# A change to a kernel

A Trainium2 kernel in Tile. Each change is traced through the code before it is run; then its result is given, and at the end why.

## The inputs

From the reference program:

~~~python
D_MODEL = 1024
BATCH = 1
SEQ = 1024
DEPTH = 1
DEC_BATCH = 1
DEC_SEQ = 64
PAST_LEN = 512
CHUNK = 64
LEFT_CHUNKS = 8
BAND = 512
N_HEADS_SB = 8
N_HEADS_CB = 8
HEAD_DIM = 64
WIDTH_SB = 512
WIDTH_CB = 512
REL_CLIP = 128
Q_BLOCK = 128
EPS = 1e-6
NEG_INF = -1e30
ATTN_SCALE = 0.125
IN_COLS = 6144
SPLIT_POINTS = (512, 1024, 1536, 2048, 2560, 3072, 3584, 4096, 5120)
kernel_name = "hybrid_stickbreak_chunkband_stream_step"
_drawn_inputs = setup_inputs
def setup_inputs(seed: int = 0) -> dict:
    key = jax.random.key(seed)
    ks = jax.random.split(key, 14)
    f = jnp.float32
    r = min(BAND, PAST_LEN)
    def nrm(k, shape, scale):
        return jax.random.normal(k, shape, f) * scale
    return {
        "x_prompt": nrm(ks[0], (BATCH, SEQ, D_MODEL), 1.0),
        "x_sample": nrm(ks[1], (DEC_BATCH, DEC_SEQ, D_MODEL), 1.0),
        "cache_sb_k": nrm(ks[2], (DEPTH, DEC_BATCH, PAST_LEN, N_HEADS_SB, HEAD_DIM), 1.0),
        "cache_sb_v": nrm(ks[3], (DEPTH, DEC_BATCH, PAST_LEN, N_HEADS_SB, HEAD_DIM), 1.0),
        "cache_cb_k": nrm(ks[4], (DEPTH, DEC_BATCH, r, N_HEADS_CB, HEAD_DIM), 1.0),
        "cache_cb_v": nrm(ks[5], (DEPTH, DEC_BATCH, r, N_HEADS_CB, HEAD_DIM), 1.0),
        "norm_w": 1.0 + nrm(ks[6], (DEPTH, D_MODEL), 0.05),
        "w_in": nrm(ks[7], (DEPTH, D_MODEL, IN_COLS), D_MODEL ** -0.5),
        "q_norm_w": 1.0 + nrm(ks[8], (DEPTH, HEAD_DIM), 0.05),
        "k_norm_w": 1.0 + nrm(ks[9], (DEPTH, HEAD_DIM), 0.05),
        "rel_bias": nrm(ks[10], (DEPTH, N_HEADS_CB, 2 * REL_CLIP + 1), 0.5),
        "w_proj_sb": nrm(ks[11], (DEPTH, WIDTH_SB, D_MODEL), WIDTH_SB ** -0.5),
        "w_proj_cb": nrm(ks[12], (DEPTH, WIDTH_CB, D_MODEL), WIDTH_CB ** -0.5),
        "w_out": nrm(ks[13], (DEPTH, D_MODEL, D_MODEL), D_MODEL ** -0.5),
    }
def setup_inputs(seed=0):
    import zlib
    import numpy as np
    out = dict(_drawn_inputs(seed))
    spreads = {}
    factors = {'cache_sb_k': 4.589, 'cache_cb_k': 3.275, 'q_norm_w': 8.0, 'rel_bias': 4.11}
    for name, (base, spread) in spreads.items():
        noise = np.random.default_rng([zlib.crc32(name.encode()), seed]).standard_normal(out[name].shape)
        drawn = base * np.exp(spread * noise) if base else spread * noise
        out[name] = jnp.asarray(drawn.astype(out[name].dtype))
    for name, factor in factors.items():
        out[name] = (out[name] * factor).astype(out[name].dtype)
    return out
~~~

## The kernel

This version passes the check below. Parts that the changes do not touch are left out, as marked.

~~~python
from contextlib import ExitStack
import concourse.bass as bass
import concourse.tile as tile
from concourse import mybir
from concourse._compat import with_exitstack
from concourse.masks import make_identity
F32 = mybir.dt.float32
F32R = mybir.dt.float32r
AF = mybir.ActivationFunctionType
OP = mybir.AluOpType
AX = mybir.AxisListType
PS = bass.MemoryType.PSUM
DR = bass.MemoryType.DRAM
D = 1024
KT = 8
NP = 1024
NS = 64
T = NP + NS
NT = 9
PAST = 512
NPAIR = 4
EPS = 1e-6
BIG = 1e30
CH = [(0, 384), (384, 768), (768, 1088)]
HF = T // 2
XC = [(0, 256), (256, HF)]
@with_exitstack
def hybrid_step_kernel(ctx: ExitStack, tc: tile.TileContext, x_prompt, x_sample, c_sbk, c_sbv, c_cbk, c_cbv,
# ... lines 29 to 31 left out
    V, A, G, TE, SP = nc.vector, nc.scalar, nc.gpsimd, nc.tensor, nc.sync
# ... lines 33 to 36 left out
    c_sbk, c_sbv, c_cbk, c_cbv = (a[0, 0].rearrange("t h d -> t (h d)") for a in (c_sbk, c_sbv, c_cbk, c_cbv))
# ... lines 38 to 41 left out
    def rdma(out, in_):
        out, in_ = (a if isinstance(a, bass.AP) else a[:] for a in (out, in_))
        SP.dma_start(out.bitcast(F32), in_.bitcast(F32))
    def rows(t):
        return 128 if t < 8 else NS
    def tok(prompt, sample, t):
        return prompt[t * 128:(t + 1) * 128] if t < 8 else sample[:, :]
    def xc(t):
        return t * 128 if t < 4 else HF + (t - 4) * 128
    def pieces(a, b):
        out = []
        for c0, c1, n0 in ((0, 512, 0), (512, HF, NP), (HF, HF + 512, 512), (HF + 512, T, NP + 32)):
            x, y = max(a, c0), min(b, c1)
            if x < y:
                out.append((x - a, n0 + x - c0, y - x))
        return out
    dram = ctx.enter_context(tc.tile_pool(name="dram", bufs=1, space=DR))
    d_sbv = dram.tile([T, 512], F32, name="d_sbv")
    d_cbv = dram.tile([T, 512], F32, name="d_cbv")
    d_qT = {b: [dram.tile([128, 2, T], F32R, name=f"d_q{b}T{p}") for p in range(NPAIR)] for b in ("sb", "cb")}
    d_kT = {b: [dram.tile([128, 2, T], F32R, name=f"d_k{b}T{p}") for p in range(NPAIR)] for b in ("sb", "cb")}
    d_cT = {b: [dram.tile([128, 2, PAST], F32R, name=f"d_c{b}T{p}") for p in range(NPAIR)] for b in ("sb", "cb")}
    d_z = {b: [dram.tile([128, T], F32, name=f"d_z{b}{p}") for p in range(NPAIR)] for b in ("sb", "cb")}
    d_g = {b: [dram.tile([128, T], F32, name=f"d_g{b}{u}") for u in range(KT)] for b in ("sb", "cb")}
    d_o = {b: [dram.tile([128, T], F32, name=f"d_o{b}{p}") for p in range(NPAIR)] for b in ("sb", "cb")}
    d_rb = [dram.tile([128, 768], F32, name=f"d_rb{h}") for h in range(8)]
    consts = ctx.enter_context(tc.tile_pool(name="consts", bufs=1))
    def pad(pool, n):
        pool.tile([128, n // 4], F32, name=f"pad{n}", bufs=1)
    pad(consts, 96)
    ident = consts.tile([128, 128], F32, name="ident")
    make_identity(nc, ident)
    pad(consts, 64)
    wpool = ctx.enter_context(tc.tile_pool(name="wp", bufs=2))
    class Weights:
        def __init__(self):
            self.src, self.raw, self.sp = {}, {}, {}
        def load(self, key, pool, src, shape, extra="", nx=1):
            raw = pool.tile(shape, F32, name="wraw" + extra, bufs=nx if extra else 2)
            SP.dma_start(raw, src)
            self.raw[key] = (raw, pool, shape, extra)
        def hi(self, key):
            raw, pool, shape, extra = self.raw[key]
            h = pool.tile(shape, F32R, name="whi" + extra, bufs=2)
            A.activation(h, raw, AF.Copy)
            self.sp[key] = (h, None)
        def lo(self, key, eng=None):
            raw, pool, shape, extra = self.raw.pop(key)
            h = self.sp[key][0]
            l = pool.tile(shape, F32R, name="wlo" + extra, bufs=2)
            (eng or G).tensor_tensor(out=l, in0=raw, in1=h[:].bitcast(F32), op=OP.subtract)
            self.sp[key] = (h, l)
        def split(self, key, eng=None):
            self.hi(key)
            self.lo(key, eng)
    W = Weights()
    def load_unit(j):
        c = units[j][1]
        W.load(("u", j), wpool, w_in[:, c:c + 128].rearrange("(k p) n -> p k n", p=128), [128, KT, 128])
    xpool = ctx.enter_context(tc.tile_pool(name="xn", bufs=1, side="right"))
    x0 = xpool.tile([128, 4, T], F32R, name="xa")
    xm = xpool.tile([128, 2, 4, T], F32R, name="xm")
    x3 = xpool.tile([128, 4, T], F32R, name="xb")
    xhl = [[x0[:], xm[:, 0]], [xm[:, 1], x3[:]]]
    def xk(s, k):
        return xhl[s][k // 4][:, k % 4]
# ... lines 108 to 113 left out
    units = [("ev_act", 5120 + 128 * j, (AF.Copy, d_g["cb"][j])) for j in range(KT)]
    def put_t(dst, src):
        A.activation(dst[0], src, AF.Copy)
        V.tensor_tensor(out=dst[1], in0=src, in1=dst[0].bitcast(F32), op=OP.subtract)
    def make_t(tm, pool):
        x = lambda s, h, k, c: xhl[s][h][:, k, c * HF:(c + 1) * HF].bitcast(F32)
        def put(n, k, src):
            put_t([tm[n][s][:, k] for s in range(2)], src)
        def sub(a, b, k):
            d = pool.tile([128, HF], F32, name="d")
            V.tensor_tensor(out=d, in0=x(0, *a[:1], k, a[1]), in1=x(0, *b[:1], k, b[1]), op=OP.subtract)
            V.tensor_tensor(out=d, in0=d, in1=x(1, *a[:1], k, a[1]), op=OP.add)
            V.tensor_tensor(out=d, in0=d, in1=x(1, *b[:1], k, b[1]), op=OP.subtract)
            return d
        def less(h, c, d, k):
            e = pool.tile([128, HF], F32, name="d")
            V.tensor_tensor(out=e, in0=x(0, h, k, c), in1=d, op=OP.subtract)
            V.tensor_tensor(out=e, in0=e, in1=x(1, h, k, c), op=OP.add)
            return e
        def sums_of(k):
            d = sub((0, 1), (0, 0), k)
            yield 0, k, d
            d = less(1, 1, d, k)
            yield 1, k, d
            yield 3, k, less(1, 0, d, k)
            yield 2, k, sub((1, 1), (0, 1), k)
        held = None
# ... lines 141 to 147 left out
    psF = ctx.enter_context(tc.tile_pool(name="af", bufs=2, space=PS))
    with ExitStack() as ph:
        sx = ExitStack()
        natx = sx.enter_context(tc.tile_pool(name="natx", bufs=2))
        pn = ph.enter_context(tc.tile_pool(name="pn", bufs=2, side="right"))
        p1x = ExitStack()
        p1 = p1x.enter_context(tc.tile_pool(name="p1", bufs=2))
        psA = ph.enter_context(tc.tile_pool(name="p1acc", bufs=1, space=PS))
        psT = ph.enter_context(tc.tile_pool(name="p1tr", bufs=2, space=PS))
        psK = ph.enter_context(tc.tile_pool(name="p1k", bufs=1, space=PS))
        TO = [8] + list(range(8))
        NB = [1024, 2560, 2816, 2048, 2304, 1280, 3072, 3328]
        nb = len(NB)
        xts, xns, hl, cks = {}, {}, {}, {}
        def load_x(t):
            xt = p1.tile([128, D], F32, name="xt", bufs=4)
            SP.dma_start(xt[:rows(t)], tok(x_prompt, x_sample, t))
            xts[t] = xt
        def load_nat(i, h):
            W.load((i, h), wpool if h == 0 else natx,
                   w_in[h * 512:(h + 1) * 512, NB[i]:NB[i] + 256].rearrange("(k p) n -> p k n", p=128),
                   [128, 4, 256], "" if h == 0 else "x")
        load_x(8)
        nw = p1.tile([128, D], F32, name="nw", bufs=1)
# ... lines 172 to 177 left out
        half = pn.tile([128, 8], F32, name="half", bufs=1)
        G.memset(half, -0.5)
        wqk = pn.tile([128, 2, 64], F32, name="wqk", bufs=1)
        rbs = {}
        def load_rb():
            rbs[0] = p1.tile([128, 8, 257], F32, name="ck", bufs=1)
            SP.dma_start(rbs[0], rel_bias[0:1].to_broadcast([128, 8, 257]))
        def make_rb(h):
            rb = rbs[0]
            rx = p1.tile([128, 768], F32, name="rx", bufs=3)
            V.tensor_scalar(rx[:, 0:512], rb[:, h, 256:257].to_broadcast([128, 512]), -1.0, None, op0=OP.mult)
            V.tensor_scalar(rx[:, 512:768], rb[:, h, 255::-1], -1.0, None, op0=OP.mult)
            SP.dma_start(d_rb[h], rx)
        def rsqrt(dst, src, scale, n):
            G.tensor_scalar(dst, src, scale, EPS, op0=OP.mult, op1=OP.add)
            G.tensor_tensor(out=dst, in0=dst, in1=half[:src.shape[0], :n], op=OP.pow)
        rst = {}
        def prep_s(t):
            r = rows(t)
            sq = p1.tile([128, D], F32, name="sq", bufs=1)
            ms = p1.tile([128, 1], F32, name="ms", bufs=4)
            rst[t] = p1.tile([128, 1], F32, name="rs", bufs=4)
            A.activation(sq[:r], xts[t][:r], AF.Square, accum_out=ms[:r])
            rsqrt(rst[t][:r], ms[:r], 1.0 / D, 1)
        def prep_a(t):
            r = rows(t)
            xt = xts.pop(t)
            xn = p1.tile([128, D], F32, name="xn", bufs=2)
            for c in (slice(0, 512), slice(512, D)):
                V.scalar_tensor_tensor(xn[:r, c], xt[:r, c], rst[t][:r], nw[:r, c], op0=OP.mult, op1=OP.mult)
            xns[t] = xn
        xs = pn.tile([128, KT, 128], F32R, name="xs", bufs=1)
        def prep_b(t):
            r = rows(t)
            xn = xns.pop(t)
            for hf in range(2):
                pt = psT.tile([128, 4, 128], F32, name="pt")
# ... lines 215 to 225 left out
        def fold(pool, ps):
            n = ps.shape[-1]
            lo = pool.tile([64, 256], F32, name="fl", bufs=1)
            A.activation(lo[:, :n], ps[64:128], AF.Copy)
            V.tensor_tensor(out=lo[:, :n], in0=ps[0:64], in1=lo[:, :n], op=OP.add)
            return lo
        def evac_nat(i, t, ps):
# ... lines 233 to 238 left out
            if grp in (2, 6):
                v = pn.tile([128, 256], F32, name="vst", bufs=3)
# ... lines 241 to 250 left out
            sq = p1.tile([128, 256], F32, name="sqn")
            ms = p1.tile([128, 4], F32, name="msn")
            rs = p1.tile([128, 4], F32, name="rsn", bufs=3)
            qn = p1.tile([128, 4, 64], F32, name="qn", bufs=5)
# ... lines 255 to 272 left out
        def post_nat(i, t, qn):
# ... lines 274 to 277 left out
            if t in (8, 4):
                hl[0] = p1.tile([128, 2, 2, 576], F32R, name="hl", bufs=3)
            h = hl[0]
            pt = psK.tile([128, 2, 128], F32, name="pk")
# ... lines 282 to 294 left out
        def cache_load(b):
            src = c_sbk if b == "sb" else c_cbk
            ck = p1.tile([128, 4, 512], F32, name="ck", bufs=1)
            SP.dma_start(ck, src.rearrange("(t p) c -> p t c", p=128))
            cks[b] = ck
        def cache_pair(b, p):
            pt = psK.tile([128, 4, 128], F32, name="pc")
            for t in range(4):
                TE.transpose(pt[:, t], cks[b][:, t, p * 128:(p + 1) * 128], ident)
            h = p1.tile([128, 2, 512], F32R, name="hc", bufs=1)
            A.activation(h[:, 0], pt[:].rearrange("p t c -> p (t c)"), AF.Copy)
            V.tensor_tensor(out=h[:, 1], in0=pt[:].rearrange("p t c -> p (t c)"), in1=h[:, 0].bitcast(F32),
                            op=OP.subtract)
            rdma(d_cT[b][p], h)
        raws, blk, sums = {}, {}, {}
        def load_raw(n):
            if n >= 2 * len(pairs):
                if n == 2 * len(pairs):
                    load_unit(0)
                return
            i, h = divmod(n, 2)
            c = pairs[i][1]
            own = n % 3 == 2
            raws[n] = (natx if own else wpool).tile([128, 4, 256], F32, name="wrawx" if own else "wraw",
                                                    bufs=1 if own else 2)
            SP.dma_start(raws[n], w_in[h * 512:(h + 1) * 512, c:c + 256].rearrange("(k p) n -> p k n", p=128))
        def presum(n):
# ... lines 322 to 326 left out
            def total(x, y, op):
                d = ws.tile([128, 4, 128], F32, name="ws")
                V.tensor_tensor(out=d, in0=x, in1=y, op=op)
                return d[:]
# ... lines 331 to 338 left out
        def prep(n):
            i, s = divmod(n, 7)
            if i >= len(pairs):
                return
            a, b = slice(0, 128), slice(128, 256)
            r1, r2 = raws[2 * i], raws[2 * i + 1] if s else None
            if s == 0:
                src = r1[:, :, a]
            elif s == 3:
                src = r2[:, :, a]
            elif s == 5:
                src = r2[:, :, b]
            else:
                src = sums[{1: 2, 2: 1, 4: 3, 6: 4}[s]]
            shape = [128, 2, 4, 128]
            if s in (2, 3, 4):
                t = natx.tile(shape, F32R, name="wlox" if s == 3 else "whix", bufs=2)
            else:
                t = wpool.tile(shape, F32R, name="whi" if s in (0, 5) else "wlo", bufs=2)
            A.activation(t[:, 0], src, AF.Copy)
            G.tensor_tensor(out=t[:, 1], in0=src, in1=t[:, 0].bitcast(F32), op=OP.subtract)
            blk[n] = t
            if s == 6:
                load_raw(2 * i + 4)
# ... lines 363 to 373 left out
        for i in range(nb):
            for ti, t in enumerate(TO):
                r = rows(t)
                last = (i, ti) >= (nb - 1, NT - 3)
                ps = (psA if ti % 3 == 2 and not last else psF).tile([128, 512], F32, name="acc")[:, :256]
# ... lines 379 to 425 left out
                if i >= 5 and p1x is not None and not pend and not raw1 and ti >= 3:
                    p1x.close()
                    p1x = None
                    tp = sx.enter_context(tc.tile_pool(name="tp", bufs=1))
                    pad(tp, 64)
                    tms = [[tp.tile([128, 4, HF], F32R, name=f"t{n}{s}") for s in "hl"] for n in range(4)]
                    ws = sx.enter_context(tc.tile_pool(name="ws", bufs=3))
                    tq = ph.enter_context(tc.tile_pool(name="tq", bufs=3))
# ... lines 434 to 463 left out
    with ExitStack() as ph:
        up = ph.enter_context(tc.tile_pool(name="a2u", bufs=3, side="right"))
        psB = ph.enter_context(tc.tile_pool(name="a2p", bufs=1, space=PS))
        LEAD, HB = 5, 4
        later = []
        def soon(n, f):
            later.append([n, f])
        def step():
            for e in later[:]:
                e[0] -= 1
                if e[0] < 0:
                    later.remove(e)
                    e[1]()
        def stores(pair, half, c, src, dst):
            a, b = XC[c]
            for o, n0, n in pieces(half * HF + a, half * HF + b):
                pair(dst[..., n0:n0 + n], src[..., o:o + n])
        def emit(i, w, half, c, src, ps):
# ... lines 482 to 484 left out
            if kind in ("sig", "silu"):
                sg = up.tile([128, 2, 288], F32R, name="hl", bufs=HB)[:, 0].bitcast(F32)
# ... lines 487 to 491 left out
            h = up.tile([128, 2, 288], F32R, name="hl", bufs=HB)
# ... lines 493 to 500 left out
            if ps:
                kf = up.tile([128, 288], F32, name="kf", bufs=2)
                V.tensor_copy(kf[:, :n], src[:, :n])
            def out():
                pt = psF.tile([128, 512], F32, name="acc")
                ko = up.tile([128, 2, 128], F32, name="ko", bufs=4)
# ... lines 507 to 509 left out
                if c == 1:
                    TE.transpose(pt[:32, 256:384], kf[:, 256:288], ident)
                    kos = up.tile([32, 128], F32, name="kos", bufs=2)
                    A.activation(kos, pt[:32, 256:384], AF.Copy)
                    SP.dma_start(o_sbk_s[32 * half:32 * half + 32, cols], kos)
                A.activation(ko[:, :2], pt[:, :256].rearrange("p (t c) -> p t c", c=128), AF.Copy)
                a = half * 512 + c * 256
                SP.dma_start(o_sbk_p[a:a + 256, cols].rearrange("(t q) c -> q t c", q=128), ko[:, :2])
            soon(2 if (w, half) == (0, 1) else 1, out)
        load_raw(2)
        for n in range(2, LEAD):
            prep(n)
            presum(n + 1)
        presum(LEAD)
        right = [lambda s: xhl[s][0][:, :, 0:HF], lambda s: tms[1][s], lambda s: tms[0][s],
                 lambda s: xhl[s][1][:, :, 0:HF], lambda s: tms[2][s], lambda s: tms[3][s],
                 lambda s: xhl[s][1][:, :, HF:T]]
        BANK = "1231223"
        for i in range(len(pairs)):
            bank, s1, u2, u3 = {}, {}, {}, {}
            for s in range(7):
                n = 7 * i + s
                prep(n + LEAD)
                presum(n + LEAD + 1)
                if n + LEAD == 7 * len(pairs) + 2:
                    W.split(("u", 0))
                if n + LEAD == 7 * len(pairs) + 1:
                    load_unit(1)
                step()
                w = blk.pop(n)
                for c, (a, b) in enumerate(XC):
                    m = b - a
                    if s < 3:
                        bank[BANK[s], c] = psB.tile([128, 512], F32, name=f"b{BANK[s]}{c}")
# ... lines 544 to 548 left out
                    if s == 0:
                        s1[c] = up.tile([128, 288], F32, name="s1")
                        A.activation(s1[c][:, :m], ps[:, :m], AF.Copy)
                    elif s in (1, 4):
                        u = up.tile([128, 288], F32, name="u2" if s == 1 else "u3")
# ... lines 554 to 572 left out
    ak = att.enter_context(tc.tile_pool(name="ak", bufs=2))
    pad(ak, 64)
    am = att.enter_context(tc.tile_pool(name="am", bufs=2))
    pad(am, 64)
    psZ = att.enter_context(tc.tile_pool(name="az", bufs=3, space=PS))
    psT = att.enter_context(tc.tile_pool(name="at", bufs=2, space=PS))
    psO = att.enter_context(tc.tile_pool(name="ao", bufs=1, space=PS))
    ab = att.enter_context(tc.tile_pool(name="ab", bufs=1))
    sbx = ExitStack()
    ax = sbx.enter_context(tc.tile_pool(name="axs", bufs=2))
    imp = ax.tile([128, NP], F32, name="imp", bufs=1)
    G.memset(imp[:, 0:896], 0.0)
    V.tensor_copy(imp[:, 896:1024], ident)
    ims = ax.tile([128, 576], F32, name="ims", bufs=1)
    G.memset(ims[:, 0:512], 0.0)
    for h in (slice(0, 64), slice(64, 128)):
        V.tensor_copy(ims[h, 512:576], ident[h, h])
    deferred = []
    def flush(every=False):
        todo = deferred[:]
        deferred.clear()
        for n, f in todo:
            if n <= 0 or every:
                f()
            else:
                deferred.append((n - 1, f))
    def store_later(dst, src):
        deferred.append((0, lambda: SP.dma_start(dst, src)))
    def place_k(dst, src, o0, o1, a, b):
        for hd in range(2):
            for m in range(2):
                rdma(dst[m * 64:m * 64 + 64, hd, a:b], src[hd * 64:hd * 64 + 64, m, o0:o1])
    def place_q(dst, src, o0, o1):
        for hd in range(2):
            c = 64 * hd if o0 == NP else 0
            for dup in range(2):
                rdma(dst[dup * 64:dup * 64 + 64, 2 * hd:2 * hd + 2, c:c + o1 - o0],
                     src[hd * 64:hd * 64 + 64, :, o0:o1])
    SQ, KS, VP, BI, st, wT, zts = {}, {}, {}, {}, {}, {}, {}
    sqs = am.tile([128, 4, 128], F32R, name="sqs", bufs=1)
    G.memset(sqs[:].bitcast(F32), 0.0)
    def alloc_q(key, ci):
        if ci == 3:
            SQ[key, 3] = sqs
        else:
            n = min(CH[ci][1], NP) - CH[ci][0]
            SQ[key, ci] = am.tile([128, 4, n], F32R, name=f"sq{ci}", bufs=2 if ci == 2 else 1)
        return SQ[key, ci]
    def alloc_k(key, s):
        if s:
            KS[key, 1] = ak.tile([128, 2, 576], F32R, name="kss", bufs=1)
        else:
            KS[key, 0] = ak.tile([128, 2, NP], F32R, name="ks", bufs=2)
        return KS[key, s]
    def load_v(b, p):
        src, cache = (d_sbv, c_sbv) if b == "sb" else (d_cbv, c_cbv)
        c = slice(p * 128, (p + 1) * 128)
        vp = am.tile([128, 8, 128], F32, name="vp", bufs=2)
        vs = am.tile([128, 5, 128], F32, name="vs", bufs=1)
        SP.dma_start(vp, src[0:NP, c].rearrange("(t q) c -> q t c", q=128))
        SP.dma_start(vs[:, 0:4], cache[:, c].rearrange("(t q) c -> q t c", q=128))
        SP.dma_start(vs[0:64, 4], src[NP:T, c])
        VP[b, p] = (vp, vs)
    def load_q(b, p, ci):
        x, y = CH[ci] if ci < 3 else (NP, T)
        if ci < 3:
            y = min(y, NP)
        place_q(alloc_q((b, p), ci), d_qT[b][p][:], x, y)
    def load_k(b, p, s):
        if s:
            place_k(alloc_k((b, p), 1), d_cT[b][p][:], 0, 512, 0, 512)
            place_k(KS[(b, p), 1], d_kT[b][p][:], NP, T, 512, 576)
        else:
            place_k(alloc_k((b, p), 0), d_kT[b][p][:], 0, NP, 0, NP)
    def ev_act(func, dst, ci, a, b, ps):
        n = b - a
        sg = am.tile([128, 384], F32, name="sg", bufs=3)
        A.activation(sg[:, :n], ps[:, :n], func)
        for o, n0, m in pieces(a, b):
            store_later(dst[:, n0:n0 + m], sg[:, o:o + m])
    KIND = {"ev_act": ev_act}
    late = {}
    ogq = []
    def og_step(now):
        if ogq and now:
            f, ci, p = ogq.pop(0)
            f("sb", ci, p)
            if f is og_hi and p and ci < 2:
                load_og("sb", ci + 1, late["y"], [p - 1])
            elif f is og_lo and p == NPAIR - 1 and ci < 2:
                load_og("sb", ci + 1, late["y"], [p])
    def run_fill():
        for j, (kind, c, args) in enumerate(units):
            wh, wl = W.sp.pop(("u", j))
            for ci, (a, b) in enumerate(CH):
                ps = psF.tile([128, 512], F32, name="acc")
                for k in range(KT):
                    for n, (w, x) in enumerate(((wh, 0), (wh, 1), (wl, 0))):
                        TE.matmul(ps[:, :b - a], w[:, k], xk(x, k)[:, a:b], start=k == 0 and n == 0,
                                  stop=k == KT - 1 and n == 2)
                        if ci == k == n == 0 and j + 1 == len(units):
                            load_og("sb", 0, late["y"])
                            late["tbx"] = ExitStack()
                            late["tbp"] = late["tbx"].enter_context(tc.tile_pool(name="tbp", bufs=1, side="right"))
                            load_gate(late["tbp"], "gt", 0, d_g["sb"][0:2], 0)
                        if ci == 1 and k == 0 and n == 0:
                            if j + 2 < len(units):
                                load_unit(j + 2)
                            else:
                                load_proj(j + 2 - len(units))
                            W.split(("u", j + 1) if j + 1 < len(units) else ("p", 0))
                        if k == KT - 1 and n == 2:
# ... lines 685 to 691 left out
        late["tbt"] = xpool.tile([128, KT, T], F32, name="xm")
# ... lines 693 to 696 left out
    def og(b, s, p):
        return xhl[s][s][:, p] if b == "sb" else late["og"][s][:, p]
    def tb(u):
        return late["tbt"][:, u]
    def load_proj(i):
        if i < 8:
            w = w_proj_sb if i < 4 else w_proj_cb
            c = (i % 4) * 256
            if i < 4:
                W.load(("p", i), wpool, w[:, c:c + 256].rearrange("(k p) n -> p k n", p=128), [128, 4, 256])
                return
            raw = wpool.tile([128, 4, 256], F32, name="wraw")
            for g in range(2):
                n = 512 * g + 128 * (i - 4)
                SP.dma_start(raw[:, :, 128 * g:128 * g + 128], w[:, n:n + 128].rearrange("(k p) n -> p k n", p=128))
            W.raw["p", i] = (raw, wpool, [128, 4, 256], "")
    ots = {}
    def load_og(b, ci, stage, ps=range(NPAIR)):
        a, e = CH[ci]
        for p in ps:
            if b == "sb":
                ots[ci, p] = stage.tile([128, 384], F32, name="ot", bufs=4)
            elif p % 2 == 0:
                t = stage.tile([128, 2, 384], F32, name="ot", bufs=2)
                ots[ci, p], ots[ci, p + 1] = t[:, 0], t[:, 1]
            SP.dma_start(ots[ci, p][:, :e - a], d_o[b][p][:, a:e])
    def og_hi(b, ci, p):
        a, e = CH[ci]
        A.activation(og(b, 0, p)[:, a:e], ots[ci, p][:, :e - a], AF.Copy)
    def og_lo(b, ci, p):
        a, e = CH[ci]
        ot = ots.pop((ci, p))
        (V if p % 2 else G).tensor_tensor(out=og(b, 1, p)[:, a:e], in0=ot[:, :e - a],
                                          in1=og(b, 0, p)[:, a:e].bitcast(F32), op=OP.subtract)
    def make_og(b, ci):
        for p in range(NPAIR):
            og_hi(b, ci, p)
            og_lo(b, ci, p)
    gts = {}
    def load_gate(pool, name, key, us, ci):
        a, e = CH[ci]
        gts[key] = pool.tile([128, 2, 384], F32, name=name, bufs=2)
        for w, d in enumerate(us):
            SP.dma_start(gts[key][:, w, :e - a], d[:, a:e])
    def proj_sb(pool):
        load = lambda j: j < 12 and load_gate(pool, "gt", j, d_g["sb"][2 * (j // 3):2 * (j // 3) + 2], j % 3)
        for j in range(12):
# ... lines 744 to 752 left out
            for uu in range(2):
                cw = slice(uu * 128, uu * 128 + 128)
                ps = psF.tile([128, 512], F32, name="acc")
# ... lines 756 to 764 left out
    def load_gcb(j):
        if j < 12:
            i, ci = divmod(j, 3)
            load_gate(*((late["tbp"], "gt") if j % 4 < 2 else (late["y"], "ot")), ("cb", j),
                      (d_g["cb"][i], d_g["cb"][i + 4]), ci)
    def sig(j):
        if j < 12:
            a, e = CH[j % 3]
            t = gts["cb", j][:, :, :e - a]
            A.activation(t, t, AF.Sigmoid)
    def proj_cb(j):
# ... lines 776 to 787 left out
        if ci:
            ps = late["psB"].tile([128, 2, 512], F32, name=f"b{ci + 1}")
            pp = [ps[:, uu] for uu in range(2)]
        else:
            pp = [late["psA"].tile([128, 512], F32, name=f"b1{uu}") for uu in range(2)]
# ... lines 793 to 804 left out
    def kept(u, a, e):
        hh, hl = late["h"][u // 4]
        return hh[:, u % 4, a:e], hl[:, u % 4, a:e], tb(u)[:, a:e]
    def keep_hi(j):
        i, ci = divmod(j, 3)
        a, e = CH[ci]
        for u, z in ((i, 512), (i + 4, NP)):
            if a < min(e, z):
                hh, _, f = kept(u, a, min(e, z))
                A.activation(hh, f, AF.Copy)
    def keep_lo(j):
        i, ci = divmod(j, 3)
        a, e = CH[ci]
        for u, z in ((i, 512), (i + 4, NP)):
            if a < min(e, z):
                hh, hl, f = kept(u, a, min(e, z))
                G.tensor_tensor(out=hl, in0=f, in1=hh.bitcast(F32), op=OP.subtract)
    def sums_h(k):
        f, tk = late["tbt"], late["tk"][k]
        x = lambda h, c: f[:, k + 4 * h, 512 * c:512 * c + 512]
        d = [psF.tile([128, 512], F32, name="acc")[:] for _ in range(2)]
        def high(n):
            for j in range(2):
                A.activation(tk[:, 0, n + j], d[j], AF.Copy)
        def low(n):
            for j in range(2):
                V.tensor_tensor(out=tk[:, 1, n + j], in0=d[j], in1=tk[:, 0, n + j].bitcast(F32), op=OP.subtract)
# ... lines 832 to 836 left out
        V.tensor_tensor(out=d[1], in0=x(1, 1), in1=d[0], op=OP.subtract)
        V.tensor_tensor(out=d[0], in0=x(1, 0), in1=d[1], op=OP.subtract)
# ... lines 839 to 845 left out
    def fill(n):
        n += owed[0]
        owed[0] = 0
        while n > 0:
            if prog[0] == len(units) - 2 and "sb" not in late:
                owed[0] = n
                return
            v = next(gen, None)
            if not v:
                return
            n -= 1
    seq = [(b, p, t, hd) for b in ("sb", "cb") for p in range(NPAIR) for t in [8] + list(range(8))
           for hd in range(2) if t < 8 or hd == 0]
    def band(b, t):
        if t == 8:
            return 0, 576
        if b == "sb":
            return 0, (t + 1) * 128
        k0 = max(0, t - 4)
        return k0, (t + 1 - k0) * 128
    def qk(i):
        b, p, t, hd = seq[i]
# ... lines 868 to 871 left out
        be = am.tile([128, NP], F32, name="be", bufs=4)
# ... lines 873 to 876 left out
        if b == "sb":
            kp = ax.tile([128, NP + 2], F32, name="kp", bufs=3)
            G.memset(kp[:r, n:n + 1], 0.0)
        else:
            kp = am.tile([128, 4], F32, name="sm", bufs=6)
            bt = BI[2 * p + hd] if t < 8 else BI["s", p]
            off = 0 if t == 8 else 640 - n
        for j, (x, y) in enumerate(hs):
            z = psZ.tile([128, 512], F32, name="z")
# ... lines 886 to 888 left out
            for e, h in parts:
                TE.matmul(z[:, :m], s[:, e, q0:q0 + 128], ks[:, h, o + x:o + y], start=e == parts[0][0],
                          stop=e == parts[-1][0])
            if b == "sb":
                A.activation(kp[:r, x:y], z[:r, :m], AF.Sigmoid, scale=-0.125)
                A.activation(be[:r, x:y], z[:r, :m], AF.Sigmoid, scale=0.125)
            else:
                V.tensor_tensor_reduce(be[:r, x:y], z[:r, :m], bt[:r, off + x:off + y], 1.0,
                                       BIG if j == 0 else kp[:r, j - 1:j], OP.add, OP.min, kp[:r, j:j + 1])
        st[i] = (be, kp)
    def soft(i):
        n = band(*seq[i][::2])[1]
        be, kp = st[i]
        j = 1 if n > 512 else 0
        A.activation(be[:, :n], be[:, :n], AF.Exp, bias=kp[:, j:j + 1], scale=-1.0, accum_out=kp[:, 2:3])
    def mid(i):
        b, p, t, hd = seq[i]
        r = 128
        k0, n = band(b, t)
        be, kp = st[i]
        if b == "sb":
            im = ims[:] if t == 8 else imp[:, NP - n:NP]
            V.tensor_tensor_scan(kp[:r, n - 1::-1], kp[:r, n - 1::-1], im[:, ::-1], 0.0, op0=OP.mult, op1=OP.add)
            V.tensor_tensor(out=be[:r, :n], in0=be[:r, :n], in1=kp[:r, 1:n + 1], op=OP.mult)
        else:
            V.reciprocal(kp[:r, 3:4], kp[:r, 2:3])
            A.activation(be[:r, :n], be[:r, :n], AF.Copy, scale=kp[:r, 3:4])
    def wbase(b, j):
        return max(0, 2 * j - 4) if b == "cb" and j < 4 else 0
    flip = [0]
    def tr(i):
        b, p, t, hd = seq[i]
        r = 128
        k0, n = band(b, t)
        be, _ = st.pop(i)
# ... lines 924 to 930 left out
        for g, kbs in groups.items():
            wk = (b, p, j, hd, g)
            if wk not in wT:
                wT[wk] = ak.tile([128, 4, 256], F32, name="wT", bufs=4)
            w = wT[wk]
            pt = psT.tile([128, 4, 128], F32, name="pt")
# ... lines 937 to 945 left out
            if m:
                flip[0] += 1
                if b == "sb" or flip[0] % 4 == 0:
                    A.activation(w[:, sl:sl + m, q0:q0 + r], pt[:, :m, :r], AF.Copy)
                else:
                    V.tensor_copy(w[:, sl:sl + m, q0:q0 + r], pt[:, :m, :r])
    def load_z(b, p, j):
        zt = am.tile([128, 256], F32, name="zt", bufs=3)
        nq = 256 if j < 4 else 64
        SP.dma_start(zt[:, :nq], d_z[b][p][:, 256 * j:256 * j + nq])
        zts[b, p, j] = zt
    def av(b, p, j):
        o = psO.tile([128, 256], F32, name="o")
        vp, vs = VP[b, p]
# ... lines 960 to 970 left out
        for si, (kb, c0, c1) in enumerate(steps):
# ... lines 972 to 974 left out
            for hd in range(2):
                TE.matmul(o[hd * 64:hd * 64 + 64, c0:c1], vv[:kr, kb, hd * 64:hd * 64 + 64],
                          wT[b, p, j, hd, s // 4][:kr, s % 4, c0:c1] if j < 4 else
                          wT[b, p, j, 0, s // 4][:kr, s % 4, 64 * hd:64 * hd + 64],
                          start=si == 0, stop=si == len(steps) - 1)
        os = zts.pop((b, p, j))
        V.tensor_tensor(out=os[:, :nq], in0=o[:, :nq], in1=os[:, :nq], op=OP.mult)
        store_later(d_o[b][p][:, 256 * j:256 * j + nq], os[:, :nq])
        for k in [k for k in wT if k[:3] == (b, p, j)]:
            wT.pop(k)
    def prefetch(b, p, t):
        nb_, np_ = (b, p + 1) if p + 1 < NPAIR else ("cb", 0) if b == "sb" else (None, None)
        if t == 8:
            load_q(b, p, 1)
        elif t == 0:
            load_q(b, p, 2)
        if nb_ is None:
            return
        if t == 2:
            load_k(nb_, np_, 0)
        elif t == 3:
            load_k(nb_, np_, 1)
        elif t == 5:
            load_q(nb_, np_, 3)
        elif t == 6:
            load_q(nb_, np_, 0)
        elif t == 7:
            load_v(nb_, np_)
        if b == "cb" and t == 4:
            load_bias(2 * np_)
            load_bias(2 * np_ + 1)
    def load_bias(h):
        bt = ab.tile([128, 640], F32, name="bias", bufs=4)
        src = d_rb[h][0:1, 127:128]
        SP.dma_start(bt, bass.AP(tensor=src.tensor, offset=src.offset, ap=[[767, 128], [1, 640]]))
# ... lines 1010 to 1012 left out
        if h % 2:
            bs = BI["s", h // 2] = ab.tile([128, 576], F32, name="bsm", bufs=1)
# ... lines 1015 to 1019 left out
    for f in (lambda: load_q("sb", 0, 3), lambda: load_k("sb", 0, 0), lambda: load_q("sb", 0, 0),
              lambda: (load_v("sb", 0), load_z("sb", 0, 4)), lambda: None, lambda: None):
# ... lines 1022 to 1024 left out
    FP = 180
    n_sb = 72 * 5 - 24
    n_cb = 72 * (len(units) - 2) - n_sb + FP
    wt = {"sb": lambda n: n, "cb": lambda n: n + 150}
    tot = {b: sum(wt[b](band(b, t)[1]) for bb, p, t, hd in seq if bb == b) for b in ("sb", "cb")}
    amount = {"sb": n_sb, "cb": n_cb}
    acc, emitted = 0.0, 0
    LAG = 3
    avq = []
    for i in range(len(seq) + LAG + 1):
        m = 0
        if i < len(seq):
            b, p, t, hd = seq[i]
            if b == "cb" and p == 0 and t == 8 and hd == 0:
                sbx.close()
                yst = ExitStack()
                late["y"] = yst.enter_context(tc.tile_pool(name="ay", bufs=2))
# ... lines 1042 to 1048 left out
        if i < len(seq):
# ... lines 1050 to 1058 left out
            emitted += m
        if 0 < i <= len(seq) and seq[i - 1][0] == "sb":
            mid(i - 1)
        flush()
        if i < len(seq) and seq[i][:3] == ("cb", 0, 1) and hd == 1:
            late["sb"] = True
        fill(m // 2)
        while avq:
            av(*avq.pop(0))
        if 0 <= i - LAG < len(seq):
            tr(i - LAG)
# ... lines 1070 to 1076 left out
    hp = ctx.enter_context(tc.tile_pool(name="hp", bufs=1))
    wslot = lambda n, dt=F32: hp.tile([128, 4, 256], dt, name=f"wo{n}")
# ... lines 1079 to 1081 left out
    tk = late["tk"] = [hp.tile([128, 2, 4, 512], F32R, name=f"tk{k}") for k in range(3)]
    late["h"] = {0: [hp.tile([128, 4, 512], F32R, name=f"h0{s}") for s in "hl"]}
    m4 = ExitStack()
    gp = m4.enter_context(tc.tile_pool(name="ogc", bufs=1))
    late["og"] = [gp.tile([128, NPAIR, T], F32R, name=f"og{s}") for s in range(2)]
    late["y"] = m4.enter_context(tc.tile_pool(name="p4", bufs=2))
    oraw, oblk, osum = {}, {}, {}
    def w_quarter(i, r, w):
        c = 512 * i + 256 * w
        return w_out[512 * r:512 * r + 512, c:c + 256].rearrange("(k p) n -> p k n", p=128)
    def load_ow(n, pool, name, bufs=None):
        oraw[n] = pool.tile([128, 4, 256], F32, name=name, bufs=bufs)
        SP.dma_start(oraw[n], w_quarter(*n))
    _lp = load_proj
    def load_proj(i):
        if i < 8:
            _lp(i)
        else:
            load_ow((0, i - 8, 0), wpool, "wraw", 2)
    OP_ = [0, 3, 2, 1, 4, "b", 5, 6]
    def prep_o(n, eng=G):
# ... lines 1103 to 1107 left out
        def total(name, x, y, op):
            d = (late["ev"][1][:, 8:12] if name is None
                 else late["ow2"].tile([128, 4, 256], F32, name=name, bufs=1)[:])
            V.tensor_tensor(out=d, in0=x, in1=y, op=op)
            return d
# ... lines 1113 to 1118 left out
        elif s in (4, 6):
# ... lines 1120 to 1122 left out
        if q % 4 < 2:
            h, l = (wpool.tile([128, 4, 256], F32R, name=x, bufs=2) for x in ("whi", "wlo"))
# ... lines 1125 to 1130 left out
    for ci in range(3):
# ... lines 1132 to 1134 left out
        if ci == 2:
# ... lines 1136 to 1138 left out
            late["h"][1] = [xpool.tile([128, 4, T], F32R, name=f"x{s}") for s in "ab"]
# ... lines 1140 to 1145 left out
    psA = late["psA"] = ctx.enter_context(tc.tile_pool(name="o5", bufs=1, space=PS))
    late["psB"] = m4.enter_context(tc.tile_pool(name="p5", bufs=1, space=PS))
# ... lines 1148 to 1171 left out
    psB = ctx.enter_context(tc.tile_pool(name="o6", bufs=1, space=PS))
    ow1 = late["ow"] = ctx.enter_context(tc.tile_pool(name="ow1", bufs=2))
    s1 = [ow1.tile([128, 2, 256], F32, name="s1", bufs=2) for _ in range(2)]
    hs = ow1.tile([128, KT, 128], F32R, name="hs", bufs=1)
    load_ow((0, 0, 1), ow1, "qraw", 2)
    load_ow((0, 1, 1), ow1, "qraw", 2)
    ow = late["ow2"] = ctx.enter_context(tc.tile_pool(name="ow2", bufs=2))
    slots = [ow.tile([128, 2, 256], F32, name="xr", bufs=2) for _ in range(2)]
    osum[1] = wsum[2][:]
    tk.append(ow1.tile([128, 2, 4, 512], F32R, name="tk3", bufs=1))
    def parts_hs():
        f = late["tbt"][:, :, NP:T]
        A.activation(hs[:, :, 0:64], f, AF.Copy)
        G.tensor_tensor(out=hs[:, :, 64:128], in0=f, in1=hs[:, :, 0:64].bitcast(F32), op=OP.subtract)
    def last_sums():
# ... lines 1187 to 1196 left out
        late["ev"] = xpool.tile([128, 34, 256], F32, name="xm")
        late["ev"] = [late["ev"][:, 17 * j:17 * j + 17] for j in range(2)]
    xrs = {}
    def load_r(i, w, half, c=0, eng=A):
        cs = slice(512 * i + 256 * w, 512 * i + 256 * w + 256)
        if half is None:
            xrs[i, w, None, 0] = ow.tile([64, 256], F32, name="xs", bufs=1)
            eng.dma_start(xrs[i, w, None, 0], x_sample[:, cs])
            return
        xr = xrs[i, w, half, c] = slots.pop(0)
        slots.append(xr)
        a = 512 * half + 256 * c
        eng.dma_start(xr, x_prompt[a:a + 256, cs].rearrange("(t q) n -> q t n", q=128))
    def store_y(i, w, half, c, y):
        cs = slice(512 * i + 256 * w, 512 * i + 256 * w + 256)
        a = 512 * half + 256 * c
        A.dma_start(y_p[a:a + 256, cs].rearrange("(t q) n -> q t n", q=128), y)
# ... lines 1214 to 1217 left out
    OB = {0: 1, 1: 2, 2: 3, 3: 1, 4: 2, 5: 2, 6: 3}
# ... lines 1219 to 1221 left out
    def parts():
        ev, ev2 = late["ev"]
        return ([ev[:, 2 * c:2 * c + 2] for c in range(2)], [ev[:, 4 + 2 * c:6 + 2 * c] for c in range(2)],
                [e[:, 12 + 2 * j:14 + 2 * j] for j in range(2) for e in (ev, ev2)])
    for i in range(2):
# ... lines 1227 to 1229 left out
        for q, s in enumerate(OP_):
# ... lines 1231 to 1244 left out
            for c in range(2) if s != "b" else ():
                if s < 3:
                    bank[OB[s], c] = (psB if s else psA).tile([128, 2, 256], F32, name=f"b{OB[s]}{c}")
# ... lines 1248 to 1279 left out
            for s_, wh, wl in ([] if n == 0 else [(0,) + first, (3, wh, wl)] if n == 1 else
# ... lines 1281 to 1283 left out
                if r == 0:
                    sam[w] = (psB.tile([128, 2, 256], F32, name="b20")[:, 0] if n < 2
                              else psF.tile([128, 512], F32, name="acc")[:, :256])
# ... lines 1287 to 1290 left out
                if r == 1:
                    cs = slice(512 * i + 256 * w, 512 * i + 256 * w + 256)
                    lo = ow.tile([64, 256], F32, name="fl", bufs=1)
# ... lines 1294 to 1309 left out
_INS = ['x_prompt', 'x_sample', 'cache_sb_k', 'cache_sb_v', 'cache_cb_k', 'cache_cb_v', 'norm_w', 'w_in',
        'q_norm_w', 'k_norm_w', 'rel_bias', 'w_proj_sb', 'w_proj_cb', 'w_out']
_OUTS = [(1, 1024, 1024), (1, 64, 1024),
         (1, 1, 1024, 8, 64), (1, 1, 1024, 8, 64), (1, 1, 512, 8, 64), (1, 1, 512, 8, 64),
         (1, 1, 64, 8, 64), (1, 1, 64, 8, 64), (1, 1, 64, 8, 64), (1, 1, 64, 8, 64)]
def kernel(**inputs):
# ... lines 1316 to 1321 left out
    for name in _INS:
        a = _np.ascontiguousarray(inputs[name])
        arrays[f"in_{name}_dram"] = a
        args.append(nc.dram_tensor(f"in_{name}_dram", a.shape, mybir.dt.from_np(a.dtype),
                                   kind="ExternalInput").ap())
    for i, shape in enumerate(_OUTS):
        args.append(nc.dram_tensor(f"out_{i}_dram", shape, F32, kind="ExternalOutput").ap())
# ... lines 1329 to 1333 left out
~~~

## The check

Each version is built for the chip and then run in the instruction-level simulator with its race detector on. The run must end, and the outputs must be finite and agree with the reference within bounds. A version can fail by a data race, a semaphore race, a deadlock, NaN or inf, wrong values, a read of memory that it has not written, or a refusal by the build. The simulator fills memory that was never written with NaN and refuses most reads of bytes that still belong to an earlier tile. Tile gives a tile its slot at its first write; tiles of one tag take their slots in the order in which the code first writes them, while other ready work may be reordered; a deadlock over slots is found when the kernel is built. The race detector takes semaphore waits and drains, with what follows from them, as order. Queue order serves between TensorE's matmuls and transposes, except in the row-tile case below; on another engine it does not order a compute instruction's write after an earlier compute instruction's read, whatever the distance. It also counts as data races, when nothing orders them, two engines on one PSUM bank and 32-partition quadrant, reads included; two matmuls from different row tiles of one tiling mode into one bank and quadrant; and two Pool instructions in which different Q7 cores both read or both write the same 16 partitions, the cores being counted from each operand's start partition. A wait on an engine's compute instruction covers its earlier compute instructions. Most reads of SBUF or PSUM bytes last written under another tensor's name are refused, padding included.

## Change 1, to the kernel above

~~~diff
--- before.py
+++ after.py
@@ -57,6 +57,7 @@
         return out
     dram = ctx.enter_context(tc.tile_pool(name="dram", bufs=1, space=DR))
     d_sbv = dram.tile([T, 512], F32, name="d_sbv")
+    d_dv = dram.tile([T + PAST, 512], F32, name="d_dv")
     d_cbv = dram.tile([T, 512], F32, name="d_cbv")
     d_qT = {b: [dram.tile([128, 2, T], F32R, name=f"d_q{b}T{p}") for p in range(NPAIR)] for b in ("sb", "cb")}
     d_kT = {b: [dram.tile([128, 2, T], F32R, name=f"d_k{b}T{p}") for p in range(NPAIR)] for b in ("sb", "cb")}
@@ -516,6 +517,35 @@
                 a = half * 512 + c * 256
                 SP.dma_start(o_sbk_p[a:a + 256, cols].rearrange("(t q) c -> q t c", q=128), ko[:, :2])
             soon(2 if (w, half) == (0, 1) else 1, out)
+        dvs = []
+        def dv_load(r0, rows_, cur, prev, c):
+            a, b = (up.tile([128, 256], F32, name=x, bufs=2) for x in ("dva", "dvb"))
+            if len(prev) == 1 and prev[0] is None:
+                G.memset(a[0:1], 0.0)
+                SP.dma_start(a[1:rows_], cur[0:rows_ - 1, c])
+            else:
+                o = 0
+                for q in prev:
+                    SP.dma_start(a[o:o + q.shape[0]], q[:, c])
+                    o += q.shape[0]
+            SP.dma_start(b[:rows_], cur[:, c])
+            dvs.append((r0, rows_, c, a, b))
+        def dv_sub():
+            r0, r, c, a, b = dvs.pop(0)
+            G.tensor_tensor(out=a[:r], in0=a[:r], in1=b[:r], op=OP.subtract)
+            soon(0, lambda: SP.dma_start(d_dv[r0:r0 + r, c], a[:r]))
+        dv_jobs = []
+        for c in (slice(0, 256), slice(256, 512)):
+            for r0, src, n in ((0, d_sbv, 8), (NP, c_sbv, 4)):
+                for t in range(n):
+                    o = 128 * t
+                    dv_jobs.append((r0 + o, 128, src[o:o + 128], [src[o - 1:o + 127]] if t else [None], c))
+            dv_jobs.append((NP + PAST, NS, d_sbv[NP:T], [c_sbv[PAST - 1:PAST], d_sbv[NP:T - 1]], c))
+        def dv_step(load):
+            if load and dv_jobs:
+                dv_load(*dv_jobs.pop(0))
+            elif not load and (len(dvs) > 1 or dvs and not dv_jobs):
+                dv_sub()
         load_raw(2)
         for n in range(2, LEAD):
             prep(n)
@@ -536,6 +566,8 @@
                 if n + LEAD == 7 * len(pairs) + 1:
                     load_unit(1)
                 step()
+                if i > 1:
+                    dv_step(n % 2)
                 w = blk.pop(n)
                 for c, (a, b) in enumerate(XC):
                     m = b - a
@@ -582,11 +614,21 @@
     ax = sbx.enter_context(tc.tile_pool(name="axs", bufs=2))
     imp = ax.tile([128, NP], F32, name="imp", bufs=1)
     G.memset(imp[:, 0:896], 0.0)
-    V.tensor_copy(imp[:, 896:1024], ident)
+    V.tensor_tensor_scan(imp[:, 896:1024], ident, ident, 0.0, op0=OP.max, op1=OP.max)
     ims = ax.tile([128, 576], F32, name="ims", bufs=1)
     G.memset(ims[:, 0:512], 0.0)
     for h in (slice(0, 64), slice(64, 128)):
-        V.tensor_copy(ims[h, 512:576], ident[h, h])
+        V.tensor_tensor_scan(ims[h, 512:576], ident[h, h], ident[h, h], 0.0, op0=OP.max, op1=OP.max)
+    vl = ax.tile([128, NPAIR, 16], F32, name="vl", bufs=1)
+    vrow = ax.tile([16, 512], F32, name="vrow", bufs=1)
+    def load_vl():
+        SP.dma_start(vrow[0:8], d_sbv[0:NP].rearrange("(t q) c -> t q c", q=128)[:, 127])
+        SP.dma_start(vrow[8:9], d_sbv[T - 1:T])
+    def make_vl():
+        pt = psT.tile([128, 4, 128], F32, name="pt")
+        for p in range(NPAIR):
+            TE.transpose(pt[:, p, 0:9], vrow[0:9, p * 128:(p + 1) * 128], ident[0:9, 0:9])
+        V.tensor_copy(vl[:, :, 0:9], pt[:, :, 0:9])
     deferred = []
     def flush(every=False):
         todo = deferred[:]
@@ -596,8 +638,8 @@
                 f()
             else:
                 deferred.append((n - 1, f))
-    def store_later(dst, src):
-        deferred.append((0, lambda: SP.dma_start(dst, src)))
+    def store_later(dst, src, n=0):
+        deferred.append((n, lambda: SP.dma_start(dst, src)))
     def place_k(dst, src, o0, o1, a, b):
         for hd in range(2):
             for m in range(2):
@@ -625,13 +667,13 @@
             KS[key, 0] = ak.tile([128, 2, NP], F32R, name="ks", bufs=2)
         return KS[key, s]
     def load_v(b, p):
-        src, cache = (d_sbv, c_sbv) if b == "sb" else (d_cbv, c_cbv)
+        src, cache, n0 = (d_dv, d_dv[NP:NP + PAST], NP + PAST) if b == "sb" else (d_cbv, c_cbv, NP)
         c = slice(p * 128, (p + 1) * 128)
         vp = am.tile([128, 8, 128], F32, name="vp", bufs=2)
         vs = am.tile([128, 5, 128], F32, name="vs", bufs=1)
         SP.dma_start(vp, src[0:NP, c].rearrange("(t q) c -> q t c", q=128))
         SP.dma_start(vs[:, 0:4], cache[:, c].rearrange("(t q) c -> q t c", q=128))
-        SP.dma_start(vs[0:64, 4], src[NP:T, c])
+        SP.dma_start(vs[0:64, 4], src[n0:n0 + NS, c])
         VP[b, p] = (vp, vs)
     def load_q(b, p, ci):
         x, y = CH[ci] if ci < 3 else (NP, T)
@@ -680,7 +722,7 @@
                                 load_unit(j + 2)
                             else:
                                 load_proj(j + 2 - len(units))
-                            W.split(("u", j + 1) if j + 1 < len(units) else ("p", 0))
+                            W.split(("u", j + 1) if j + 1 < len(units) else ("p", 0), None if "sb" in late else V)
                         if k == KT - 1 and n == 2:
                             KIND[kind](*args, ci, a, b, ps)
                             if ci == 2:
@@ -874,10 +916,7 @@
             s, ks, q0 = SQ[key, 3], KS[key, 1], 0
         else:
             s, ks, q0 = SQ[key, t // 3], KS[key, 0], (t % 3) * 128
-        if b == "sb":
-            kp = ax.tile([128, NP + 2], F32, name="kp", bufs=3)
-            G.memset(kp[:r, n:n + 1], 0.0)
-        else:
+        if b == "cb":
             kp = am.tile([128, 4], F32, name="sm", bufs=6)
             bt = BI[2 * p + hd] if t < 8 else BI["s", p]
             off = 0 if t == 8 else 640 - n
@@ -890,12 +929,11 @@
                 TE.matmul(z[:, :m], s[:, e, q0:q0 + 128], ks[:, h, o + x:o + y], start=e == parts[0][0],
                           stop=e == parts[-1][0])
             if b == "sb":
-                A.activation(kp[:r, x:y], z[:r, :m], AF.Sigmoid, scale=-0.125)
-                A.activation(be[:r, x:y], z[:r, :m], AF.Sigmoid, scale=0.125)
+                A.activation(be[:r, x:y], z[:r, :m], AF.Sigmoid, scale=-0.125)
             else:
                 V.tensor_tensor_reduce(be[:r, x:y], z[:r, :m], bt[:r, off + x:off + y], 1.0,
                                        BIG if j == 0 else kp[:r, j - 1:j], OP.add, OP.min, kp[:r, j:j + 1])
-        st[i] = (be, kp)
+        st[i] = (be, kp if b == "cb" else None)
     def soft(i):
         n = band(*seq[i][::2])[1]
         be, kp = st[i]
@@ -908,8 +946,7 @@
         be, kp = st[i]
         if b == "sb":
             im = ims[:] if t == 8 else imp[:, NP - n:NP]
-            V.tensor_tensor_scan(kp[:r, n - 1::-1], kp[:r, n - 1::-1], im[:, ::-1], 0.0, op0=OP.mult, op1=OP.add)
-            V.tensor_tensor(out=be[:r, :n], in0=be[:r, :n], in1=kp[:r, 1:n + 1], op=OP.mult)
+            V.tensor_tensor_scan(be[:r, n - 1::-1], be[:r, n - 1::-1], im[:, ::-1], 0.0, op0=OP.mult, op1=OP.max)
         else:
             V.reciprocal(kp[:r, 3:4], kp[:r, 2:3])
             A.activation(be[:r, :n], be[:r, :n], AF.Copy, scale=kp[:r, 3:4])
@@ -950,7 +987,7 @@
                 else:
                     V.tensor_copy(w[:, sl:sl + m, q0:q0 + r], pt[:, :m, :r])
     def load_z(b, p, j):
-        zt = am.tile([128, 256], F32, name="zt", bufs=3)
+        zt = am.tile([128, 256], F32, name="zt", bufs=4)
         nq = 256 if j < 4 else 64
         SP.dma_start(zt[:, :nq], d_z[b][p][:, 256 * j:256 * j + nq])
         zts[b, p, j] = zt
@@ -978,8 +1015,14 @@
                           wT[b, p, j, 0, s // 4][:kr, s % 4, 64 * hd:64 * hd + 64],
                           start=si == 0, stop=si == len(steps) - 1)
         os = zts.pop((b, p, j))
-        V.tensor_tensor(out=os[:, :nq], in0=o[:, :nq], in1=os[:, :nq], op=OP.mult)
-        store_later(d_o[b][p][:, 256 * j:256 * j + nq], os[:, :nq])
+        if b == "sb":
+            for x in range(0, nq, 128):
+                y = min(x + 128, nq)
+                c = 2 * j + x // 128
+                V.scalar_tensor_tensor(os[:, x:y], o[:, x:y], vl[:, p, c:c + 1], os[:, x:y], op0=OP.add, op1=OP.mult)
+        else:
+            V.tensor_tensor(out=os[:, :nq], in0=o[:, :nq], in1=os[:, :nq], op=OP.mult)
+        store_later(d_o[b][p][:, 256 * j:256 * j + nq], os[:, :nq], 1)
         for k in [k for k in wT if k[:3] == (b, p, j)]:
             wT.pop(k)
     def prefetch(b, p, t):
@@ -1018,12 +1061,13 @@
                                                              ap=[[767, 64], [1, 576]]))
     load_k("sb", 0, 1)
     for f in (lambda: load_q("sb", 0, 3), lambda: load_k("sb", 0, 0), lambda: load_q("sb", 0, 0),
-              lambda: (load_v("sb", 0), load_z("sb", 0, 4)), lambda: None, lambda: None):
+              lambda: (load_v("sb", 0), load_z("sb", 0, 4)), load_vl, lambda: None):
         fill(24)
         flush()
         f()
+    make_vl()
     FP = 180
-    n_sb = 72 * 5 - 24
+    n_sb = 336
     n_cb = 72 * (len(units) - 2) - n_sb + FP
     wt = {"sb": lambda n: n, "cb": lambda n: n + 150}
     tot = {b: sum(wt[b](band(b, t)[1]) for bb, p, t, hd in seq if bb == b) for b in ("sb", "cb")}
@@ -1060,7 +1104,7 @@
         if 0 < i <= len(seq) and seq[i - 1][0] == "sb":
             mid(i - 1)
         flush()
-        if i < len(seq) and seq[i][:3] == ("cb", 0, 1) and hd == 1:
+        if i == len(seq) // 2 + LAG + 2:
             late["sb"] = True
         fill(m // 2)
         while avq:
~~~

### Trace

1. The diff, hunk by hunk.
- New DRAM tile `d_dv` [1600, 512].
- `dv_load`, `dv_sub`, `dv_jobs`, `dv_step`: SBUF tags `dva`, `dvb` ([128, 256], bufs 2) in pool `up`; they write row differences of V into `d_dv`.
- `dv_step(n % 2)` is called in the pair loop for `i > 1`.
- `imp`, `ims`: the identity copy becomes a max scan; new tiles `vl`, `vrow` in `ax`; `make_vl` uses PSUM tag `pt`.
- `store_later` gains a delay `n`.
- `load_v` for "sb" reads `d_dv`.
- `W.split` runs `lo` on V until "sb" is in `late`.
- `qk`, `mid`: `kp` is gone for "sb"; one sigmoid and one mult/max scan in `be`.
- `zt` bufs 3 to 4; `av` adds `vl`; the store is delayed by one flush.
- `load_vl` and `make_vl` are called; `n_sb = 336`; `late["sb"]` is set at another trip.

2. Is the algebra the same? The old scan gives P_j = keep_j·P_{j+1} + im_j, with im one at the query's diagonal, and weight beta_j·P_{j+1} = P_{j+1} − P_j for j below the diagonal d. At j = d the weight is beta_d·P_{d+1} = 0. The new scan gives max(keep_j·state, im_j). The max scan of `ident` is 1 for columns ≥ d, so P_j = 1 there and P_j = keep_j·P_{j+1} below. With v_{−1} = 0 and P_n = 1, summation by parts gives Σ(P_{j+1} − P_j)v_j = v_{n−1} + Σ P_j(v_{j−1} − v_j). `dv_sub` forms `a − b` = previous row minus current row, and `vl` supplies v_{n−1}. The identity holds.

3. Does `vl` index the right row? `vrow[t]` is `d_sbv` row 128t + 127 for t = 0..7, and `vrow[8]` is row T − 1 = 1087. In `av`, `c = 2 * j + x // 128` gives 0, 1 for j = 0, then 6, 7 for j = 3, and 8 for j = 4 (nq = 64). Partitions of `o` are the pair's 128 channels, matching `pt[:, p, 0:9]`. Only columns 0:9 of `vl` and rows 0:9 of `vrow` are read, and both are written. The transpose is fp32 into one bank, and `scalar_tensor_tensor` takes a single PSUM input. Clean.

4. Are the job rows right? Prompt t = 0: `a[0]` = 0, `a[1:128]` = rows 0..126. For t = 3: rows 383..510 against 384..511. The cache goes to `d_dv[1024:1536]`. The sample job takes `c_sbv[511]` then `d_sbv[1024:1087]`, 1 + 63 = 64 rows, into `d_dv[1536:1600]`. `load_v` reads exactly 0:1024, 1024:1536 and 1536:1600. The `len(prev) == 1` test short-circuits for the two-element list. The layout is consistent.

5. Do all jobs run? There are 2 × (8 + 4 + 1) = 26 jobs. The definition of `pairs` is left out. The printed constants bound it: 6144 columns, less `NB` (8 × 256 = 2048), less `units` (8 × 128 = 1024), leave 3072, and `load_raw` takes 256 columns a pair, so 12 pairs. Steps with `i > 1` run n = 14..83.
- n = 14: `dvs` is empty and jobs remain, so nothing happens.
- Loads fall on odd n: job k at n = 15 + 2k, job 25 at n = 65.
- n = 16: `len(dvs)` is 1 with jobs left, no subtract. n = 18 subtracts job 0; job k follows at 18 + 2k.
- n = 66 subtracts job 24 (`dvs` holds 2); n = 68 subtracts job 25 through `dvs and not dv_jobs`.
- The last store is traced in `step()` at n = 69, inside the loop.

All of `d_dv` is written before `load_v("sb", 0)`.

6. Can two slots of `dva` and `dvb` deadlock? Job 0 loads at 15, job 1 at 17, the subtract of job 0 is at 18. At n = 19 `step()` runs first, takes the counter from 0 to −1 and issues the store of job 0's `a`. Only then does `dv_step(1)` load job 2. The last reader of slot 0 is therefore traced before the new first write, on every trip. No cycle forms.

7. Is `d_sbv` written first? `evac_nat` is partly left out. `NB` covers only 1024 and 1280 in group 2, and the `vst` path for `grp in (2, 6)` lies in the earlier phase, so the writes are traced before the new reads. `d_sbv` is a pool tile with tracked dependencies.

8. Pool rule. `G.memset(a[0:1])` only writes partition 0, and `dv_sub` has all operands starting at partition 0, so each Q7 core keeps its own 16 partitions. The G instructions in `prep` also start at partition 0. The Trainium skill, GPSIMD Engine Reference, warns of stale reads only across different cores; partition 0 belongs to core 0 in both instructions, and Tile adds the wait for the read after write.

9. The `ims` scan has both inputs `ident[h, h]`, starting in the same quadrant, so the two-quadrant hazard does not arise. The in-place reversed scan has the form the old `kp` scan had, with output equal to its first input element by element. The removed `kp[:r, n:n + 1]` memset served only the removed multiply. `be[:, :n]` is fully written by the sigmoid before the scan.

10. Does the delayed store fit `zt`? A store queued in `av` at trip i is now issued at the flush of trip i + 2, one later, and `zt` gains one slot to match. The call of `load_z` in the trip loop and the final flush are left out.

11. Does `load_og("sb", 0)` follow every "sb" store? `seq` has 2 × 4 × 17 = 136 entries. The old trigger ("cb", 0, t = 1, hd = 1) is index 68 + 1 + 2 + 1 = 72. The new one is 68 + 3 + 2 = 73, one later. The last "sb" entry, 67, is transposed at trip 70; its `av` runs at trip 71. The flush at 72 turns the count 1 into 0, and the flush at 73 issues the store, before `late["sb"] = True` on that trip. `fill` holds at unit `len(units) - 2` until then. The order closes with no margin but closes. `n_sb` was 360 − 24 = 336, unchanged.

12. Lifetime of `vl`. It sits in `ax`, and `sbx.close()` comes at trip 68, while `av` for ("sb", 3) still reads `vl` up to trip 71. The old `ax` tiles were last read in `mid(67)`, which is traced at trip 68 after `sbx.close()` (`imp`, `kp`), so use after close already occurs on the printed lines. Pool `ay` opens in the freed space, but its first tile is written by `load_og` no earlier than trip 73, after the last read of `vl` is traced. What else lines 1042 to 1048 allocate is left out.

13. Space and rounding. `up` grows by 4 KiB per partition; the total cannot be formed. `ax` loses 3 × 4104 bytes and gains 2304, and `am` gains 1 KiB. PSUM tags are unchanged. The sums cancel over up to 128 terms of weight 1 with fp32 operands, an error near 1e-6 to 1e-5 of V's scale.

14. Weighing. No fault follows from the printed lines. The riskiest new access is the read of `vl` in `av` after `sbx.close()`, closed by `late["sb"] = True` at trip 73 gating the first printed write into `ay`. Behind it come the 4 KiB in `up` and the max/max scan being refused by the build. The forecast is a pass.

Verdict before the run: it passes the check (chance of passing: 66 in 100).

### Result

The version passed the check. It also gave the right result on a Trainium2 chip.

## Why change 1 passed

A near version deadlocked:

~~~text
DeadlockException: Deadlock detected!
Tile dva_4083 (needed by I-4085, InstDMACopy from kernel.py::529) is waiting for a slot of tag 'dva' (without tag= or offset=, a tile's tag is its name) of pool 'a2u' (bufs=2); all of that tag's slots are held by dva_3905, dva_3976.
Tile ko_4277 (needed by I-4280, InstActivation from kernel.py::516) is waiting for a slot of tag 'ko' (without tag= or offset=, a tile's tag is its name) of pool 'a2u' (bufs=4); all of that tag's slots are held by ko_4123, ko_4129, ko_4180, ko_4186.
If the tiles on a line above must be live at the same time, raise bufs= for their tag or give some of them another tag.
  line 1373, in kernel: with _tile.TileContext(nc) as tc:
~~~

From that version to this one:

~~~diff
--- before.py
+++ after.py
@@ -542,9 +542,9 @@
                     dv_jobs.append((r0 + o, 128, src[o:o + 128], [src[o - 1:o + 127]] if t else [None], c))
             dv_jobs.append((NP + PAST, NS, d_sbv[NP:T], [c_sbv[PAST - 1:PAST], d_sbv[NP:T - 1]], c))
-        def dv_step():
-            if len(dvs) > 1 or dvs and not dv_jobs:
+        def dv_step(load):
+            if load and dv_jobs:
+                dv_load(*dv_jobs.pop(0))
+            elif not load and (len(dvs) > 1 or dvs and not dv_jobs):
                 dv_sub()
-            if dv_jobs:
-                dv_load(*dv_jobs.pop(0))
         load_raw(2)
         for n in range(2, LEAD):
@@ -567,6 +567,6 @@
                     load_unit(1)
                 step()
-                if i > 1 and n % 2:
-                    dv_step()
+                if i > 1:
+                    dv_step(n % 2)
                 w = blk.pop(n)
                 for c, (a, b) in enumerate(XC):
~~~

The tightest place is the two-slot tag `dva`. `dv_sub` subtracts in place into `a`, so the last reader of a `dva` slot is the store into `d_dv`, and `soon(0, ...)` puts that store off until the next `step()`. The loads that refill the slot are issued by `SP` as well.

With `dv_step(n % 2)` the subtract of job k is traced at n = 18 + 2k. At n = 19 + 2k `step()` issues its store, and only then does `dv_load` start job k + 2 in the freed slot. At most two `dva` tiles are live.

In the near version one call ran `dv_sub()` and then `dv_load`: job 0 loaded at n = 15, job 1 at 17, and at 19 job 2 was loaded while the store of job 0 still waited for n = 20. A third `dva` tile was first written with both slots held. The message states this rule: dva_4083, needed by a DMA copy, waits on tag 'dva' (bufs=2), held by dva_3905 and dva_3976. The releasing store likely sat behind the blocked load on `SP`; the message does not name it. The `ko` line is likely a consequence, since the stores that free `ko` also go through `SP`. Tile found this while building, so no program existed.

The trace in hindsight. Step 6 decided it: at n = 19 `step()` issues job 0's store before `dv_step(1)` loads job 2. Step 7 is right in "`NB` covers only 1024 and 1280 in group 2": these two blocks of 256 cover columns 1024 to 1535, the whole group, which is what the step needed. Step 5 inferred 12 pairs; steps 7, 10 and 12 rested on left-out lines, and the error size in step 13 was a guess. The result settles the 4 KiB added to `up`, the legality of the max/max scan, the four `zt` slots, the reads of `vl` after `sbx.close()` and the rounding.

To carry over. When a tile's last reader is deferred through a callback list such as `soon` and is issued by the same engine as the first write of the tile that needs its slot, as the store and the load on `SP` are here, run the loop by hand and check that this reader is traced before that first write. In that case, where the engine issues its instructions in the order written, as under `tc.manual_schedule()`, the number of tiles of the tag live at that point must not exceed `bufs`.
